# A change to a kernel

A Trainium2 kernel in raw Bass for eight cores. Each change is traced through the code before it is run; then its result is given, and at the end why.

## The inputs

From the reference program:

~~~python
D_MODEL = 1024
BATCH = 8
SEQ = 8192
DEPTH = 1
EPS = 1e-6
D_FF = 2816
A_WIDTH = 1024
A_GROUPS = 8
A_GROUP_DIM = A_WIDTH // A_GROUPS
A_CHUNK = 128
B_HEADS = 4
B_KEY_DIM = D_MODEL // 2
B_VAL_DIM = D_MODEL
B_HEAD_K = B_KEY_DIM // B_HEADS
B_HEAD_V = B_VAL_DIM // B_HEADS
B_GATE_RANK = 16
B_GATE_TAU = 16.0
B_CHUNK = 64
IN_SIZES = (A_WIDTH, A_WIDTH,
            B_KEY_DIM, B_KEY_DIM,
            B_VAL_DIM, B_VAL_DIM,
            B_GATE_RANK,
            2 * D_MODEL)
D_IN = sum(IN_SIZES)
kernel_name = "hybrid_gmlp_gla_macaron_block"
def setup_inputs(seed: int = 0) -> dict:
    key = jax.random.key(seed)
    ks = iter(jax.random.split(key, 32))
    L = DEPTH
    def w(shape, fan_in):
        return jax.random.normal(next(ks), shape, jnp.float32) * fan_in ** -0.5
    def gain(shape):
        return 1.0 + 0.1 * jax.random.normal(next(ks), shape, jnp.float32)
    def small(shape, scale):
        return scale * jax.random.normal(next(ks), shape, jnp.float32)
    return {
        "x": jax.random.normal(next(ks), (BATCH, SEQ, D_MODEL), jnp.float32),
        "ffn1_norm": gain((L, D_MODEL)),
        "ffn1_w_in": w((L, D_MODEL, 2 * D_FF), D_MODEL),
        "ffn1_w_out": w((L, D_FF, D_MODEL), D_FF),
        "mix_norm": gain((L, D_MODEL)),
        "w_in": w((L, D_MODEL, D_IN), D_MODEL),
        "b_gate": small((L, 2 * D_MODEL), 0.1),
        "a_ln_gain": gain((L, A_WIDTH)),
        "a_ln_bias": small((L, A_WIDTH), 0.02),
        "a_w_s": w((L, A_GROUPS, A_CHUNK, A_CHUNK), A_CHUNK),
        "a_b_s": gain((L, A_GROUPS, A_CHUNK)),
        "b_w_alpha": w((L, B_GATE_RANK, B_KEY_DIM), B_GATE_RANK),
        "b_b_alpha": small((L, B_KEY_DIM), 0.5),
        "b_head_norm": gain((L, B_HEADS, B_HEAD_V)),
        "w_proj_a": w((L, A_WIDTH, D_MODEL), A_WIDTH),
        "w_proj_b": w((L, B_VAL_DIM, D_MODEL), B_VAL_DIM),
        "w_o": w((L, D_MODEL, D_MODEL), D_MODEL),
        "ffn2_norm": gain((L, D_MODEL)),
        "ffn2_w_in": w((L, D_MODEL, 2 * D_FF), D_MODEL),
        "ffn2_w_out": w((L, D_FF, D_MODEL), D_FF),
        "final_norm": gain((D_MODEL,)),
    }
~~~

## The kernel

This version passes the check below. Parts that the changes do not touch are left out, as marked.

~~~python
import bisect
import numpy as np
from contextlib import ExitStack
import concourse.bass as bass
import concourse.mybir as mybir
from concourse.bass_utils import run_bass_kernel_spmd
F32 = mybir.dt.float32
BF16 = mybir.dt.bfloat16
AF = mybir.ActivationFunctionType
ALU = mybir.AluOpType
D = 1024
DFF = 2816
NF = DFF // 128
T = 512
# ... lines 15 to 19 left out
NRING = 5
# ... lines 21 to 31 left out
class Op:
    __slots__ = ("eng", "fn", "deps", "idx", "signal", "sigidx", "dma", "sem", "semval",
                 "cost", "lat", "tab", "dcost", "order", "start", "end", "alloc", "pts", "prio")
class Prog:
    ENGS = ("pe", "act", "dve", "pool", "sp")
    SEM_NS = 90
    AHEAD = {"pe": 200, "act": 30, "dve": 30, "pool": 30, "sp": 400}
# ... lines 39 to 44 left out
    def add(self, eng, fn, reads=(), writes=(), dma_sem=None, cost=100, lat=0, tab=None, dcost=0,
            alloc=(), after=(), prio=None):
        i = len(self.ops)
        deps = set(after)
        for k in reads:
            w = self.lw.get(k)
            if w is not None:
                deps.add(w)
        for k in writes:
            w = self.lw.get(k)
            if w is not None:
                deps.add(w)
            r = self.rd.get(k)
            if r:
                deps.update(r)
        for k in writes:
            self.lw[k] = i
            self.rd[k] = []
        for k in reads:
            if k in self.rd:
                self.rd[k].append(i)
            else:
                self.rd[k] = [i]
        deps.discard(i)
        op = Op()
        op.eng, op.fn, op.deps, op.idx = eng, fn, deps, i
        op.signal, op.sigidx = False, -1
        op.dma = dma_sem is not None
        op.sem, op.semval = dma_sem, 0
        op.cost, op.lat, op.tab, op.dcost = cost, lat, tab, dcost
        op.order = -1
        op.start = op.end = 0
        op.alloc = list(alloc)
        op.pts = {k for k in list(reads) + list(writes) if isinstance(k, PT)}
        op.prio = i if prio is None else prio
        for p in op.pts:
            p.ops.append(i)
            p.left += 1
        self.ops.append(op)
        return i
    def schedule(self):
        ops = self.ops
        n = len(ops)
        succ = [[] for _ in range(n)]
        left = [0] * n
        for op in ops:
            left[op.idx] = len(op.deps)
            for d in op.deps:
                succ[d].append(op.idx)
# ... lines 94 to 113 left out
        allocs = [h for h in heads if ops[h[1]].alloc]
# ... lines 115 to 118 left out
        while done < n:
# ... lines 120 to 127 left out
            for e in self.ENGS:
                if e in cache:
                    pick = cache[e]
                else:
# ... lines 132 to 136 left out
                    for pr, j in ready[e]:
                        if pr > cap and (e != "pool" or not ops[j].dma or pr > edge + self.DMA_AHEAD):
                            continue
                        s, banks = max(t, rt[j]), None
                        if e == "pe":
                            k = len(ops[j].alloc)
# ... lines 143 to 145 left out
                            if k:
                                s, banks = max(s, fb[k + spare - 1][0]), [b for _, b in fb[:k]]
# ... lines 148 to 160 left out
            for p, b in zip(op.alloc, banks or ()):
# ... lines 162 to 172 left out
            if op.dma:
# ... lines 174 to 179 left out
            order[e].append(op)
# ... lines 181 to 196 left out
    def finalize(self):
        ops = self.ops
        self.schedule()
        for e in self.ENGS:
            for op in self.order[e]:
                if op.dma:
# ... lines 203 to 205 left out
        for op in ops:
            keep = set()
            for d in op.deps:
# ... lines 209 to 211 left out
                keep.add(d)
# ... lines 213 to 217 left out
        seen = {e: {x: 0 for x in self.ENGS} for e in self.ENGS}
        clock = {}
        for op in self.seq:
            known = seen[op.eng]
            need = {}
            keep = set()
            for d in sorted(op.deps, key=lambda i: -pos[i]):
                o = ops[d]
                if o.dma:
                    keep.add(d)
# ... lines 228 to 232 left out
            for e, (v, d) in need.items():
                if any(clock[d2].get(e, 0) >= v for e2, (v2, d2) in need.items() if e2 != e):
                    continue
                keep.add(d)
# ... lines 237 to 241 left out
            for d in keep:
                if not ops[d].dma:
                    ops[d].signal = True
            c = dict(known)
            if not op.dma:
# ... lines 247 to 255 left out
    def emit(self, nc, es):
# ... lines 257 to 259 left out
        for e in self.ENGS:
            n = self.sig_cnt[e] // EPOCH + 1
            eng_sems[e] = [es.enter_context(nc.semaphore(f"e_{e}_{k}")) for k in range(n)]
        dma_sems = {name: es.enter_context(nc.semaphore(f"d_{name}")) for name in self.dma_cnt}
        block = es.enter_context(nc.Block())
        def run(engname, e):
            waited = {}
            table = None
            tail = {op.sem for op in self.order["sp"][-2:]}
# ... lines 269 to 273 left out
            for k, op in enumerate(self.order[engname]):
                if engname == "sp" and k == len(self.order["sp"]) - 2:
                    close([name for name in self.dma_cnt if name not in tail])
                need = {}
                for d in op.deps:
                    o = ops[d]
                    if o.dma:
# ... lines 281 to 299 left out
                if op.dma:
# ... lines 301 to 303 left out
            if engname == "sp":
                close(list(self.dma_cnt))
        @block.tensor
        def _(e):
            run("pe", e)
        @block.scalar
        def _(e):
            run("act", e)
        @block.vector
        def _(e):
            run("dve", e)
        @block.gpsimd
        def _(e):
            run("pool", e)
        @block.sync
        def _(e):
            run("sp", e)
# ... lines 321 to 325 left out
def build_nc(n_tok=SEQ):
    assert n_tok % T == 0
    n_pass = n_tok // T
# ... lines 329 to 331 left out
    def dram_in(name, shape):
        return nc.dram_tensor(name, list(shape), F32, kind="ExternalInput").ap()
    x_d = dram_in("x", (n_pass, 8, 128, T))
    w_src = {
        "f1i": dram_in("w_f1i", (11, 128, 4096)),
# ... lines 337 to 341 left out
    wst2_d = dram_in("w_f1s", (2, 4, 128, 1024))
    walr_d = dram_in("walr", (128, 256))
    cols_d = dram_in("cols", (128, 96))
# ... lines 345 to 348 left out
    y_d = nc.dram_tensor("y", [n_pass, 8, 128, T], F32, kind="ExternalOutput").ap()
    x2_d = nc.dram_tensor("s_x2", [8, 128, T], F32, kind="Internal").ap()
    w_scr = {k: nc.dram_tensor("s_" + k, list(v.shape[:-1]) + [v.shape[-1] + 64], BF16,
                               kind="Internal").ap()[:, :, 0:v.shape[-1]] for k, v in w_src.items()}
    def sb(name, shape, dt):
        return es.enter_context(nc.sbuf_tensor("sb_" + name, list(shape), dt))
    layout = [("x0", 16), ("x1", 16), ("h0", 8), ("h1", 8), ("B", 22), ("u", 8), ("mt", 8), ("vb", 8),
# ... lines 356 to 363 left out
    class Buf:
        def __init__(self, start, dt, chunk, shift=0):
            self.g, self.dt, self.n = at_g[start] + shift if isinstance(start, str) else start, dt, chunk
            self.size = chunk * (4 if dt is F32 else 2) // 1024
        def ap(self, c=0, k=1):
            if self.dt is F32:
                o = self.g * 256 + c * self.n
                return arena[:, o:o + k * self.n]
            o = self.g * 512 + c * self.n
            return arena_b[:, o:o + k * self.n]
        def key(self, c=0, k=1):
            a = self.g + c * self.size
            return [("A", i) for i in range(a, a + k * self.size)]
    X = [Buf("x0", F32, T), Buf("x1", F32, T), Buf("EE", F32, T)]
    H = [Buf("h0", BF16, T), Buf("h1", BF16, T), Buf("u", BF16, T, 44)]
    BB = [Buf("B", BF16, T), Buf("u", BF16, T), Buf("u", BF16, T, 22)]
    XR = Buf("u", F32, T, 44)
    WST = [Buf("u", F32, 1024, 22), Buf("EE", F32, 1024)]
    TMP = Buf("B", F32, T, 16)
    G = Buf("B", F32, 1024)
    Gh = Buf("B", F32, 512)
    U = Buf("u", BF16, T)
    MT = Buf("mt", BF16, T)
    V = Buf("vb", BF16, 512)
    OGT = Buf("og", BF16, T)
    EE = Buf("EE", F32, T)
    OG = Buf("EE", BF16, 1024)
    AT = Buf("at", F32, T)
    SQ = Buf("sq", F32, T)
    ACC = Buf("acc", F32, T)
    SQB = Buf("sqb", BF16, T)
    SQ0, SQ1 = Buf("u", BF16, T), Buf("u", F32, T, 8)
    ALR = Buf("alr", BF16, T)
    RS = [Buf("rstd", F32, T), Buf("tabA", F32, T), Buf("tabA", F32, T, 2)]
    RH = Buf("h1", F32, T, 6)
# ... lines 399 to 403 left out
    RING = [Buf(at_g["ring"] + 8 * i, BF16, 4096) for i in range(NRING)]
# ... lines 405 to 408 left out
    ones_b = sb("ones_b", (128, 128), BF16)
    smask = sb("smask", (128, T), F32)
    cols = sb("cols", (128, 96), F32)
# ... lines 412 to 414 left out
    CN_F1, CN_MX, CN_F2, CN_FIN, CN_BG, CN_HG = 0, 8, 16, 24, 32, 48
# ... lines 416 to 426 left out
    def pa(p, a=0, z=512):
        return ps[p.bank][:, a:z]
# ... lines 429 to 439 left out
    def pe(items, reads, writes, n=512, start=True, stop=True, alloc=(), after=()):
        items = [(o, list(pp)) for o, pp in items]
        k = sum(len(pp) for _, pp in items)
        def fn(e):
            ins = None
            for o, pp in items:
                m = len(pp)
                oa = o()
                for i, (l, r) in enumerate(pp):
                    ins = e.matmul(oa, l, r, start=start and i == 0, stop=stop and i == m - 1)
            return ins
        return P.add("pe", fn, reads, writes, cost=c_mm(n, k), lat=PE_LAT, alloc=alloc, after=after)
    def act(fn, reads, writes, n=512, k=1, tab=None, cost=None, after=()):
        return P.add("act", fn, reads, writes, cost=cost or c_act(n, k), lat=75, tab=tab, after=after)
    def dve(fn, reads, writes, n=512, k=1, fast=1, after=()):
        return P.add("dve", fn, reads, writes, cost=c_dve(n, k, fast), lat=90, after=after)
    def pool(fn, reads, writes, cost):
        return P.add("pool", fn, reads, writes, cost=cost, lat=60)
    DMA_PLAIN, DMA_CAST = 1 / 335.0, 1 / 280.0
    def dma(eng, out, in_, reads, writes, sem, nbytes, cast=False, after=()):
        return P.add(eng, lambda e: e.dma_start(out=out, in_=in_), reads, writes, dma_sem=sem,
                     cost=550 if eng == "pool" else 60, dcost=nbytes * (DMA_CAST if cast else DMA_PLAIN),
                     after=after)
    bg = []
    def step(n=1):
        for _ in range(min(n, len(bg))):
# ... lines 466 to 468 left out
    seen = set()
    casts = []
    def next_slot():
        slot = state["wcnt"] % NRING
        state["wcnt"] += 1
        return slot
    def stream(kind, j, after=(), dst=None, store=True):
        src, scr = w_src[kind][j], w_scr[kind][j]
        n = src.shape[-1]
        slot = next_slot() if dst is None else None
        buf, q = (RING[slot], f"{slot}") if dst is None else (dst, f"e{dst.g}")
        d = buf.ap()[:, 0:n]
        if (kind, j) not in seen:
            seen.add((kind, j))
            dma("pool", d, src, [], buf.key(), f"wc{q}", 128 * n * 4, cast=True, after=after)
            if store:
                dma("sp", scr, d, buf.key(), [("scr", kind, j)], f"ws{q}", 128 * n * 2)
        else:
            dma("sp", d, scr, [("scr", kind, j), ("scr", kind, j, 0)], buf.key(), f"w{q}", 128 * n * 2, after=after)
        return slot if dst is None else dst
    def stream_staged(kind, j, hook=None, at=1):
        slot = next_slot()
        loads = []
        del casts[:]
        seen.add((kind, j))
        for g in range(4):
            loads.append(dma("sp", WST[j].ap(g), wst2_d[j, g], [], WST[j].key(g),
                             f"wst{j}{g}", 524288))
            kk = Buf(RING[slot].g, BF16, 1024).key(g)
            casts.append(act(lambda e, g=g: e.copy(out=RING[slot].ap()[:, g * 1024:(g + 1) * 1024], in_=WST[j].ap(g)),
                             WST[j].key(g), kk, n=1024))
            if g == at and hook:
                hook()
        return slot, loads
    def store_w(slot, kind, j, after=()):
        dma("sp", w_scr[kind][j], RING[slot].ap(), RING[slot].key(), [("scr", kind, j)], f"ws{slot}", 1048576,
            after=after)
    def convert(name, after):
        i = MW[name]
        seen.add(("mw", i))
        dma("pool", w_scr["mw"][i], w_src["mw"][i], [], [("scr", "mw", i)], f"cv{i}", 2097152, cast=True, after=after)
    def convert_p(j, after):
        i = MW[f"p{j}"]
        seen.add(("mw", i))
# ... lines 513 to 515 left out
        dma("pool", scr[:, 0:2048], src[:, 0:2048], [], [("scr", "mw", i, 0)], f"pc{j}", 1048576, cast=True,
            after=after)
        dma("sp", pst.ap(), src[:, 2048:4096], [], pst.key(), f"ps{j % 2}", 1048576, after=after if j < 2 else ())
        for kc in range(8):
            act(lambda e, kc=kc: e.activation(
                out=half.ap()[:, kc * 256:(kc + 1) * 256], in_=pst.ap()[:, kc * 256:(kc + 1) * 256],
                func=AF.Copy, scale=cols[:, CN_HG + kc:CN_HG + kc + 1]),
                pst.key() + [("cols",)], half.key(), n=256)
        dma("sp", scr[:, 2048:4096], half.ap(), half.key(), [("scr", "mw", i)], f"pw{j % 2}", 524288)
    def stream_p(j):
        i = MW[f"p{j}"]
        slot = next_slot()
        seen.add(("mw", i))
        src = w_src["mw"][i]
        half = Buf(RING[slot].g, BF16, 2048)
        pst = Buf("B", F32, 2048, 8 * (j % 2))
        dma("pool", half.ap(0), src[:, 0:2048], [], half.key(0), f"pc{slot}", 1048576, cast=True,
            after=state["hold"])
        dma("sp", pst.ap(), src[:, 2048:4096], [], pst.key(), f"ps{j % 2}", 1048576, after=state["hold"])
        def scale(e):
            ins = None
            for kc in range(8):
                ins = e.tensor_scalar(out=half.ap(1)[:, kc * 256:(kc + 1) * 256],
                                      in0=pst.ap()[:, kc * 256:(kc + 1) * 256],
                                      scalar1=cols[:, CN_HG + kc:CN_HG + kc + 1], scalar2=1.0,
# ... lines 541 to 545 left out
    def mws(name):
        new = ("mw", MW[name]) not in seen
        if name[0] == "p":
            slot = stream_p(int(name[1])) if new else stream("mw", MW[name])
            return slot, RING[slot].ap().rearrange("p (g k n) -> p g k n", g=2, k=8)
        slot = stream("mw", MW[name], after=state["hold"] if new and name != "g0" else ())
        return slot, wview(slot, 8, 512)
    def wview(slot, k, n):
        return RING[slot].ap()[:, 0:k * n].rearrange("p (k n) -> p k n", k=k)
    def v(fn, r, w, n=512):
        return dve(fn, r, w, n=n)
    def setup0():
        v(lambda e: e.memset(ones_b[:], 1.0), [], [("ones",)])
        v(lambda e: e.memset(negh, -0.5), [], [("negh",)], n=8)
        v(lambda e: e.memset(neg16, -0.5), [], [("negh",)], n=16)
        act(lambda e: e.activation(out=small[:, 176:180], in_=negh, func=AF.Exp), [("negh",)], [("warm",)],
            n=4, tab=TAB_EXP)
    def setup():
# ... lines 564 to 569 left out
        dma("sp", u_st, umask_d, [], k_u, "c2", 65536)
        dma("sp", walr_st, walr_d, [], k_w, "c3", 131072)
        dma("sp", wal_st, wal_d, [], k_wal, "c4", 262144)
        dma("sp", wst_st, wst_d, [], k_ws, "c5", 524288)
        dma("sp", bs_st, bs_d, [], k_bs, "c6", 524288)
# ... lines 575 to 608 left out
        for part in range(3):
# ... lines 610 to 612 left out
            for half in range(2):
                pe([(lambda p=pp[half]: pa(p), [(ones_b[:], hi[:, half * 512:(half + 1) * 512])])],
                   [("ones",)] + k_hi, [pp[half]], start=part == 0, stop=part == 2,
                   alloc=[pp[half]] if part == 0 else ())
        def tabf(e):
            ins = None
            for g in range(8):
                ins = e.scalar_tensor_tensor(
                    out=TABA.ap()[:, g * 128:(g + 1) * 128], in0=pa(pp[g // 4], (g % 4) * 128, (g % 4 + 1) * 128),
                    scalar=cols[:, CN_LB + g:CN_LB + g + 1], in1=bs_st[:, g * 128:(g + 1) * 128],
                    op0=ALU.mult, op1=ALU.add)
# ... lines 624 to 628 left out
    NSETS = [([0, 1, 2, 3], ACC), ([0, 1], ACC), ([2], Buf("sq", F32, T, 6)), (range(7), ACC)]
    def norm_sq(b, c, ns=0, quick=False, after=(), late=()):
        tiles, acc = NSETS[ns]
        i = tiles[c % len(tiles)]
        buf = SQ1 if ns == 3 else SQ
        sq, ksq = (acc.ap(), acc.key()) if c == 0 else (buf.ap(i), buf.key(i))
        act(lambda e: e.activation(out=sq, in_=X[b].ap(c), func=AF.Square), X[b].key(c), ksq, after=after)
        if c > 0:
            o, ko = (SQB.ap(), SQB.key()) if c == 7 and quick else (acc.ap(), acc.key())
            dve(lambda e: e.tensor_tensor(out=o, in0=acc.ap(), in1=sq, op=ALU.add), acc.key() + ksq, ko, after=late)
# ... lines 639 to 643 left out
    def norm_head(r=0, ns=0, quick=False):
        if not quick:
            acc = NSETS[ns][1]
            dve(lambda e: e.tensor_reduce(out=nrm[:, 0:16], in_=acc.ap().rearrange("p (b t) -> p b t", t=32),
                                          axis=mybir.AxisListType.X, op=ALU.add, apply_transpose=True),
# ... lines 649 to 655 left out
            dve(lambda e: e.tensor_reduce(out=nrm[0:32, 64:80],
                                          in_=nrm[0:32, 0:64].rearrange("p (q b) -> p b q", q=4),
                                          axis=mybir.AxisListType.X, op=ALU.add),
                [("nrm", 0), ("nrm", 1)], [("nrm", 2)], n=64)
            sm = nrm[0:32, 64:80]
            pool(lambda e: e.tensor_scalar(out=sm, in0=sm, scalar1=1.0 / D, scalar2=EPS, op0=ALU.mult, op1=ALU.add),
# ... lines 662 to 674 left out
        pe([(lambda: pa(p), [(ones_b[:], SQB.ap())])], [("ones",)] + SQB.key(), [p], alloc=[p])
        rstd_of(p, r)
    def norm_finish(b, cn, hb=None, r=0, ns=0, quick=False):
        def one(c):
            src = X[b].ap(c)
            dst, key = (src, X[b].key(c)) if hb is None else (H[hb].ap(c), H[hb].key(c))
            dve(lambda e: e.scalar_tensor_tensor(
                out=dst, in0=src, scalar=cols[:, cn + c:cn + c + 1], in1=RS[r].ap(), op0=ALU.mult, op1=ALU.mult),
                X[b].key(c) + RS[r].key() + [("cols",)], key, n=560)
        return [lambda: norm_head(r, ns, quick)] + [lambda c=c: one(c) for c in range(8)]
    def raw_in(b, cn, hb, c, eng):
        g = cols[:, cn + c:cn + c + 1]
        if eng == "act":
            act(lambda e: e.activation(out=H[hb].ap(c), in_=X[b].ap(c), func=AF.Copy, scale=g),
                X[b].key(c) + [("cols",)], H[hb].key(c), n=560)
        else:
            return dve(lambda e: e.tensor_scalar(out=H[hb].ap(c), in0=X[b].ap(c), scalar1=g, scalar2=1.0,
                                                 op0=ALU.mult, op1=ALU.mult),
                       X[b].key(c) + [("cols",)], H[hb].key(c), fast=1.7)
    def load_x(p, b=None, src=None, after=(), cc=range(8), q="sp"):
        b = p % 2 if b is None else b
        last = None
        for c in cc:
            s_ = x_d[p, c] if src is None else src[c]
            last = dma(q, X[b].ap(c), s_, [] if src is None else [("x2s", c)], X[b].key(c), f"x{b}{c}",
                       128 * T * 4, after=after)
        return last
    def store_y(p, c, after=()):
        b = p % 2
        dma("sp", y_d[p, c], X[b].ap(c), X[b].key(c), [("y", b, c)], f"y{b}{c}", 128 * T * 4, after=after)
    def dense(p, pairs, wkeys, keys, cuts=None):
        cuts = [0] + list(cuts or []) + [len(pairs)]
        for a, z in zip(cuts[:-1], cuts[1:]):
            kk = [k for x in keys[a:z] for k in x]
            last = pe([(lambda a=a, z=z: pa(p), pairs[a:z])], wkeys + kk, [p], start=a == 0, stop=z == len(pairs),
                      alloc=[p] if a == 0 else ())
        return last
    def HK(hb):
        return [H[hb].key(c) for c in range(8)]
    def ffn_evict(ba, bb, B, c, r, late=False):
        i = next_at()
        if r is None:
            act(lambda e: e.activation(out=AT.ap(i), in_=pa(ba), func=AF.Silu), [ba], AT.key(i), tab=TAB_SILU)
            dve(lambda e: e.tensor_tensor(out=B.ap(c), in0=pa(bb), in1=AT.ap(i), op=ALU.mult),
                [bb] + AT.key(i), B.key(c))
            return
        dve(lambda e: e.tensor_tensor(out=AT.ap(i), in0=pa(ba), in1=RS[r].ap(), op=ALU.mult),
            [ba] + RS[r].key(), AT.key(i))
        act(lambda e: e.activation(out=AT.ap(i), in_=AT.ap(i), func=AF.Silu), AT.key(i), AT.key(i), tab=TAB_SILU)
        if late:
            dve(lambda e: e.tensor_tensor(out=B.ap(c), in0=pa(bb), in1=AT.ap(i), op=ALU.mult),
                [bb] + AT.key(i), B.key(c))
            return
        i2 = next_at()
        dve(lambda e: e.tensor_tensor(out=AT.ap(i2), in0=pa(bb), in1=RS[r].ap(), op=ALU.mult),
            [bb] + RS[r].key(), AT.key(i2))
        dve(lambda e: e.tensor_tensor(out=B.ap(c), in0=AT.ap(i), in1=AT.ap(i2), op=ALU.mult),
            AT.key(i) + AT.key(i2), B.key(c))
    def ffn_in(hb, slot, j, B, r=None, late=False):
        W = RING[slot].ap().rearrange("p (g k n) -> p g k n", g=4, k=8)
        wk = Buf(RING[slot].g, BF16, 1024)
        last = None
        for jj in range(2):
            tiles = []
            for g in (2 * jj, 2 * jj + 1):
                p = PT()
                last = dense(p, [(W[:, g, kc, :], H[hb].ap(kc)) for kc in range(8)], wk.key(g), HK(hb))
                tiles.append(p)
# ... lines 743 to 757 stand in the diff
        return last
    def ffn_row(slot, m, B, cut=True):
        W = slot.ap()[:, 0:NF * 128].rearrange("p (k n) -> p k n", k=NF)
        p = PT()
        last = dense(p, [(W[:, kc, :], B.ap(kc)) for kc in range(NF)], slot.key(), [B.key(c) for c in range(NF)],
                     ((14, 18, 20, 21) if m == 0 else (18,) if m == 1 else None) if cut else None)
        return p, last
    def ffn_out(b, slot, m, B, ns=0, quick=False, scale=None):
        p, last = ffn_row(RING[slot], m, B, ns == 0)
        if scale is not None:
            dve(lambda e: e.tensor_tensor(out=pa(p), in0=pa(p), in1=scale.ap(), op=ALU.mult), [p] + scale.key(), [p])
        dve(lambda e: e.scalar_tensor_tensor(
            out=X[b].ap(m), in0=pa(p), scalar=0.5, in1=X[b].ap(m), op0=ALU.mult, op1=ALU.add),
            [p] + X[b].key(m), X[b].key(m))
        norm_sq(b, m, ns, quick)
        return last
    def ffn_out2(slot, m, B):
        i = m % 4
        dma("sp", XR.ap(i), x_d[2, m], [], XR.key(i), f"xr{i}", 262144)
        p, last = ffn_row(RING[slot], m, B, False)
        dve(lambda e: e.scalar_tensor_tensor(
            out=XR.ap(i), in0=pa(p), scalar=0.5, in1=XR.ap(i), op0=ALU.mult, op1=ALU.add),
            [p] + XR.key(i), XR.key(i))
        dma("sp", x2_d[m], XR.ap(i), XR.key(i), [("x2s", m)], f"xs{i}", 262144)
        return last
    def ffn(b, hb, kin, kout, hooks=None):
        hooks = hooks or {}
        for j in range(11):
            ffn_in(hb, stream(kin, j), j, BB[0])
        flush()
        for m in range(8):
            ffn_out(b, stream(kout, m), m, BB[0])
            if m in hooks:
                hooks[m]()
    def ffn_last(b, hb):
        for j in range(11):
            (ffn_in_wide if j == 0 else ffn_in)(hb, stream("f2i", j), j, BB[0], 0)
        sl = [RING[stream("f2o", m)] if m < 5 else stream("f2o", m, dst=Buf("u", BF16, 4096, 8 * (m - 5)))
              for m in range(8)]
        YT = Buf("u", F32, T, 24)
        yl = y_d[n_pass - 1].rearrange("c p n -> (c p n)")
        def piece(a, z):
            n = z - a
            end = z == T
            ph = PT()
            for m in range(8):
# ... lines 804 to 806 left out
                for k0, k1 in zip(cuts[:-1], cuts[1:]):
                    pe([(lambda p=p: pa(p, 0, n), [(W[:, kc, :], BB[0].ap(kc)[:, a:z]) for kc in range(k0, k1)])],
                       sl[m].key() + [k for c in range(k0, k1) for k in BB[0].key(c)], [p], n=n,
                       start=k0 == 0, stop=k1 == NF, alloc=[p] if k0 == 0 else ())
                xs = X[b].ap(m)[:, a:z]
                kx = [("xp", m, a)]
                dve(lambda e, p=p, xs=xs: e.scalar_tensor_tensor(
                    out=xs, in0=pa(p, 0, n), scalar=0.5, in1=xs, op0=ALU.mult, op1=ALU.add),
                    [p] + X[b].key(m), kx, n=n)
# ... lines 816 to 822 left out
                if end and m > 5:
                    sq, ksq = Buf("sq", BF16, T).ap(m)[:, 0:n], Buf("sq", BF16, T).key(m)
# ... lines 825 to 828 left out
                    if m == 6:
                        pe([(lambda: pa(ph, 0, n), [(ones_b[:], SQB.ap()[:, 0:n])])], [("ones",)] + SQB.key(), [ph],
                           n=n, alloc=[ph], stop=False)
                    pe([(lambda: pa(ph, 0, n), [(ones_b[:], sq)])], [("ones",)] + ksq, [ph], n=n, start=False,
# ... lines 833 to 839 left out
                if m > 0:
                    t, kt_ = (SQB.ap()[:, 0:n], SQB.key()) if m == (5 if end else 7) else (ACC.ap()[:, 0:n],
                                                                                                   ACC.key())
                    dve(lambda e, t=t, oi=oi: e.tensor_tensor(out=t, in0=ACC.ap()[:, 0:n], in1=oi, op=ALU.add),
                        ACC.key() + ko, kt_, n=n)
                gain("act" if end else "pool")
            if not end:
                pe([(lambda: pa(ph, 0, n), [(ones_b[:], SQB.ap()[:, 0:n])])], [("ones",)] + SQB.key(), [ph], n=n,
                   alloc=[ph])
# ... lines 849 to 853 left out
            def scaled(m, k):
                src = X[b].ap(m, k).rearrange("p (c n) -> p c n", c=k)[:, :, a:z]
# ... lines 856 to 864 left out
            for h in range(2):
                o = 1024 * a + 512 * n * h
                dma("sp", yl[o:o + 512 * n].rearrange("(p c) -> p c", p=128),
# ... lines 868 to 871 left out
    def decay_alr(hb):
        p = PT()
        def fn(e):
            ins = None
            for kc in range(8):
                j = kc % 4
                ins = e.matmul(ps[p.bank][32 * j:32 * j + 32, :], walr[:, kc, :], H[hb].ap(kc),
                               start=kc < 4, stop=kc >= 4, tile_position=(0, 32 * j))
            return ins
        P.add("pe", fn, [("walr",)] + [k for x in HK(hb) for k in x], [p], cost=640, lat=PE_LAT, alloc=[p])
# ... lines 882 to 884 left out
        for q in range(1, 4):
            o, ko = (t, AT.key(i)) if q < 3 else (ALR.ap()[0:32, :], [("alr", 0)] + ALR.key())
            dve(lambda e, q=q, o=o: e.tensor_tensor(out=o, in0=pa(p)[32 * q:32 * q + 32, :], in1=t, op=ALU.add),
# ... lines 888 to 894 left out
        decay_ps[:] = [PT() for _ in range(4)]
        pp = list(decay_ps)
# ... lines 897 to 903 left out
        return lambda: P.add("pe", heads, ALR.key() + [("wal4",)], pp, cost=430, lat=PE_LAT, alloc=pp)
    decay_ps = []
    def decay_head(h, par):
# ... lines 907 to 913 left out
        dve(lambda e: e.tensor_tensor_scan(out=E2, data0=smask[:], data1=AT.ap(i), initial=0.0,
                                           op0=ALU.mult, op1=ALU.add),
# ... lines 916 to 929 left out
    def feat(slot, W, lo, hb):
        p = PT()
        dense(p, [(W[:, kc, lo:lo + 128], H[hb].ap(kc)) for kc in range(8)], RING[slot].key(), HK(hb))
        return p
    def tok(slot, W, s, hb):
        p = PT()
        dense(p, [(H[hb].ap(kc)[:, s * 128:(s + 1) * 128], W[:, kc, :]) for kc in range(8)],
              RING[slot].key(), HK(hb))
        return p
    def mix_k(hb):
        slot, W = mws("k")
        for h in range(4):
# ... lines 942 to 944 left out
            if h % 2 == 1:
                state["tk"] = P.add("sp", lambda e, h=h: e.dma_start_transpose(
# ... lines 947 to 950 left out
        slot, W = mws("q")
# ... lines 952 to 957 left out
    def scores(s):
        tk = slice(s * 128, (s + 1) * 128)
        p = PT()
        pe([(lambda h=h: pa(p, h * 128, (h + 1) * 128), [(MT.ap(4 + h)[:, tk], MT.ap(h)[:, tk])]) for h in range(4)],
           MK + MQ, [p], n=128, alloc=[p])
# ... lines 963 to 965 left out
    def state_step(s, par):
# ... lines 967 to 969 left out
        for hp in range(2):
            p = PT()
            pe([(lambda h=h, p=p: pa(p, (h % 2) * 256, (h % 2) * 256 + 256),
                 [(KTv[:, h, s, :], V.ap(2 * s + h // 2)[:, (h % 2) * 256:(h % 2) * 256 + 256])])
                for h in (2 * hp, 2 * hp + 1)], KT.key(hp) + V.key(2 * s + hp), [p], n=256, alloc=[p])
            def up(e, hp=hp, p=p):
                ins = None
                for h in (2 * hp, 2 * hp + 1):
                    a = (h % 2) * 256
                    ins = e.scalar_tensor_tensor(out=R.ap(hp)[:, a:a + 256], in0=R.ap(hp)[:, a:a + 256],
                                                 scalar=dp[:, 4 * h + sp_:4 * h + sp_ + 1],
                                                 in1=pa(p, a, a + 256), op0=ALU.mult, op1=ALU.add)
# ... lines 982 to 1001 left out
    def mix_vb(hb, par):
        sl = [mws("vb0"), mws("vb1")]
        for s in range(NSUB):
            for half in range(2):
                p = tok(*sl[half], s, hb)
                act(lambda e, s=s, half=half, p=p: e.copy(out=V.ap(2 * s + half), in_=pa(p)),
# ... lines 1008 to 1013 left out
    def rsqrt_small(ap, mul, add, n, keys):
        pool(lambda e: e.tensor_scalar(out=ap, in0=ap, scalar1=mul, scalar2=add, op0=ALU.mult, op1=ALU.add),
# ... lines 1016 to 1018 left out
    def layer_norm(s):
        bn, mvv, _ = st(s)
# ... lines 1021 to 1052 left out
    def out_chunk(s):
        tk = slice(s * 128, (s + 1) * 128)
        _, _, ss = st(s)
# ... lines 1056 to 1058 left out
        for hp in range(2):
            pe([(lambda h=h: o_ap(h), [(SC.ap(s)[:, h * 128:(h + 1) * 128],
# ... lines 1061 to 1063 left out
               SC.key(s) + V.key(2 * s + hp) + SBF.key(s) + MQ, [po[hp]], n=256, alloc=[po[hp]])
# ... lines 1065 to 1082 left out
        t = P.add("sp", lambda e: e.dma_start_transpose(out=OGTv[:, :, tk], in_=OG.ap(s)), OG.key(s),
# ... lines 1084 to 1086 left out
    def spatial(m):
        p = PT()
        pe([(lambda s=s: pa(p, s * 128, (s + 1) * 128), [(Uv[:, m, s * 128:(s + 1) * 128], WsTm[:, m, :])])
            for s in range(NSUB)], U.key(m) + [("WsTm",)], [p], n=128, alloc=[p])
        tmp = EE.ap(4 + m % 2)
        dve(lambda e: e.scalar_tensor_tensor(
# ... lines 1093 to 1095 left out
            op0=ALU.mult, op1=ALU.add), [p, ("cols",)] + TABA.key(), EE.key(4 + m % 2), n=560)
# ... lines 1097 to 1110 left out
    def mix_gate(hb, hooks=()):
        for j in range(4):
# ... lines 1113 to 1116 left out
            for jj in range(2):
# ... lines 1118 to 1129 left out
                dense(b4, [(Wp[:, 0, kc, jj * 128:(jj + 1) * 128], U.ap(kc)) for kc in range(8)],
                      RING[sp_].key(), [U.key(c) for c in range(8)], (4, 6, 7) if m == 0 else None)
                dve(lambda e, i1=i1, b4=b4, tb=tb: e.scalar_tensor_tensor(
                    out=TMP.ap(tb), in0=AT.ap(i1), scalar=1.0, in1=pa(b4), op0=ALU.add, op1=ALU.mult),
                    AT.key(i1) + [b4], TMP.key(tb))
                dense(b3, [(Wp[:, 1, kc, jj * 128:(jj + 1) * 128], OGT.ap(kc)) for kc in range(8)],
                      RING[sp_].key(), [OGT.key(c) for c in range(8)])
                dve(lambda e, i2=i2, b3=b3: e.scalar_tensor_tensor(
                    out=AT.ap(i2), in0=AT.ap(i2), scalar=1.0, in1=pa(b3), op0=ALU.add, op1=ALU.mult),
                    AT.key(i2) + [b3], AT.key(i2))
                dve(lambda e, i2=i2, tb=tb, m=m: e.tensor_tensor(
                    out=MT.ap(m), in0=TMP.ap(tb), in1=AT.ap(i2), op=ALU.add),
                    AT.key(i2) + TMP.key(tb), MT.key(m))
                step(1)
    def mix_out(b, hooks=(), raw=None):
        for g in range(2):
            slot, W = mws(f"wo{g}")
            for mi in range(4):
                m = 4 * g + mi
                p = PT()
                dense(p, [(W[:, kc, mi * 128:(mi + 1) * 128], MT.ap(kc)) for kc in range(8)],
                      RING[slot].key(), [MT.key(c) for c in range(8)], (6, 7) if m < 2 else None)
                dve(lambda e, m=m, p=p: e.scalar_tensor_tensor(
                    out=X[b].ap(m), in0=pa(p), scalar=0.5, in1=X[b].ap(m), op0=ALU.mult, op1=ALU.add),
                    [p] + X[b].key(m), X[b].key(m))
                norm_sq(b, m)
                if raw is not None:
                    raw_in(b, CN_F2, raw, m, "act")
                step(1)
                if m in hooks:
                    hooks[m]()
    later = []
    def decay_hooks(hb, par):
        return {1: lambda: later.append(decay_alr(hb)), 2: lambda: (later.pop()(), decay_head(0, par)), 3: lambda: decay_head(1, par),
# ... lines 1164 to 1182 stand in the diff
        for c in (0, 1, 2, 3, 7):
            pe([(lambda: pa(p), [(ones_b[:], SQ0.ap(c))])], [("ones",)] + SQ0.key(c), [p], start=c == 0, stop=c == 7,
               alloc=[p] if c == 0 else (), after=raws[c:c + 1])
        rstd_of(p, 0)
        load_x(1, cc=range(5))
# ... lines 1188 to 1199 stand in the diff
        slot[4] = stream("f1i", 4, after=[cast2], store=False)
        lx[2] = load_x(2, 2, after=[cast2])
        ffn_in(0, slot[1], 1, BB[0], 0, True)
        ffn_in(1, slot[1], 1, BB[1], 1, True)
        order = [(b, j) for j in (2, 3, 4) for b in (0, 1)] + [(2, j) for j in range(5)] + [
            (b, j) for j in range(5, 11) for b in range(3)]
        names = ["k", "q", "vb0", "vb1", "va0", "va1", "r0", "r1", "u0", "u1"]
        for b, j in order:
            if (b, j) == (2, 0):
                flush()
            if j not in slot:
                slot[j] = stream("f1i", j)
            e = ffn_in(b, slot[j], j, BB[b], b if b < 2 else None, True)
            if b == 1 and j == 2:
                bg.extend([(lambda c=c, e=e: [norm_sq(2, i, 0, after=[e]) for i in (c, c + 1)]) for c in (0, 2, 4, 6)])
                bg.extend(norm_finish(2, CN_F1, 2, 2))
            if (b, j) in ((2, 0), (2, 1), (1, 2), (1, 3), (1, 4)):
                store_w(slot[j], "f1i", j, after=[e])
            if b == 0 and j >= 3:
                convert(names.pop(0), [e])
        pool(lambda e: e.tensor_copy(out=RH.ap(), in_=RS[1].ap()), RS[1].key(), RH.key(), 1000)
        setup()
        slot = {}
        for t in range(11):
            for b, m in ((2, t - 3), (0, t), (1, t - 1)):
                if not 0 <= m < 8:
                    continue
                if m not in slot:
                    slot[m] = stream("f1o", m)
                if b < 2:
                    e = ffn_out(b, slot[m], m, BB[b], 1 + b, b == 0, (RS[0], RH)[b])
                else:
                    e = ffn_out2(slot[m], m, BB[b])
                if b == 0 and m in (1, 4):
# ... lines 1234 to 1245 left out
    def shared_f2(fin):
        load_x(2, 2, x2_d)
        slot = {}
        for b, j in [(0, 0), (0, 1), (1, 0), (1, 1)] + [(b, j) for j in range(2, 11) for b in range(2)]:
# ... lines 1250 to 1253 left out
            if (b, j) == (0, 4):
                bg.extend([(lambda c=c: norm_sq(2, c)) for c in range(8)])
            if (b, j) == (1, 10):
                bg.extend(norm_finish(2, CN_MX, 0))
            ffn_in(b, slot[j], j, BB[b])
        slot = {}
        hooks = decay_hooks(0, 0)
        for t in range(9):
            for b, m in ((0, t), (1, t - 1)):
# ... lines 1263 to 1266 left out
                ffn_out(b, slot[m], m, BB[b], 1 + b)
# ... lines 1268 to 1282 left out
    for p in range(n_pass):
# ... lines 1284 to 1295 left out
        if p > 2 and not last:
            load_x(p + 1)
# ... lines 1298 to 1300 left out
        if p == 2 and not last:
            load_x(p + 1, after=va)
        r = mix_r(hm, b)
        if p == 2:
            load_x(2, 0, x2_d, after=r)
        mix_u(hm)
        if p > 1 and not last:
            bg.extend([(lambda c=c, b=b: (norm_sq(1 - b, c), norm_sq(1 - b, c + 1))) for c in range(0, 8, 2)])
            bg.extend([lambda: None] + norm_finish(1 - b, CN_F1, h1))
        if p == 0:
            mix_gate(hm, {3: lambda: later.append(decay_alr(1))})
# ... lines 1312 to 1329 left out
        ffn(1 - b, h1, "f1i", "f1o")
# ... lines 1331 to 1337 left out
def _colmat(v):
    v = np.asarray(v, np.float32).reshape(-1, 128)
    return v.T
def _tiles(w, cols):
    w = w[:, cols]
    k = w.shape[0] // 128
    return w.reshape(k, 128, -1).transpose(1, 0, 2).reshape(128, -1)
def make_in_maps(inputs, n_tok=SEQ, n_cores=8):
    f = lambda k: np.ascontiguousarray(np.asarray(inputs[k], np.float32))
    n_pass = n_tok // T
    ar = np.arange
    cols = np.zeros((128, 96), np.float32)
# ... lines 1350 to 1352 left out
    cols[:, 24:32] = _colmat(f("final_norm"))
    cols[:, 32:48] = _colmat(f("b_gate")[0])
    cols[:, 48:56] = _colmat(f("b_head_norm")[0].reshape(-1))
    cols[:, 60] = EPS
    cols[:, 61] = 1.0
    cols[:, 64:72] = _colmat(f("a_ln_gain")[0])
    cols[:, 72:80] = _colmat(f("a_ln_bias")[0])
    cols[:, 80:84] = _colmat(f("b_b_alpha")[0])
    wst = np.ascontiguousarray(f("a_w_s")[0].transpose(2, 0, 1)).reshape(128, 1024)
    bs = np.ascontiguousarray(np.broadcast_to(f("a_b_s")[0].reshape(1, 1024), (128, 1024)))
    wal = np.zeros((4, 32, 512), np.float32)
    wal[:, 0:16] = f("b_w_alpha")[0]
    def ffn_in(w):
        return np.stack([np.concatenate([_tiles(w, o + 128 * (2 * j + jj) + ar(128)) for jj in range(2)
                                         for o in (0, DFF)], axis=1) for j in range(11)])
    def ffn_out(w):
        return np.stack([_tiles(w, np.r_[128 * m:128 * m + 128]) for m in range(8)])
    win = f("w_in")[0]
    wpa, wpb, wo = f("w_proj_a")[0], f("w_proj_b")[0], f("w_o")[0]
    starts = {"u0": C_U, "u1": C_U + 512, "va0": C_VA, "va1": C_VA + 512, "q": C_Q, "k": C_K,
              "vb0": C_VB, "vb1": C_VB + 512, "r0": C_R, "r1": C_R + 512}
    mix = []
    for name in MW_NAMES:
        if name in starts:
            mix.append(_tiles(win, starts[name] + ar(512)))
        elif name[0] == "g":
            j = int(name[1])
            mix.append(_tiles(win, np.r_[C_G + 256 * j:C_G + 256 * j + 256,
                                         C_G + 1024 + 256 * j:C_G + 1024 + 256 * j + 256]))
        elif name[0] == "p":
            j = int(name[1])
            c = 256 * j + ar(256)
            mix.append(np.concatenate([_tiles(wpa, c), _tiles(wpb, c)], axis=1))
        else:
# ... lines 1387 to 1393 stand in the diff
        "walr": np.ascontiguousarray(np.concatenate(
            [_tiles(win, C_ALR + ar(16)).reshape(128, 8, 16), np.zeros((128, 8, 16), np.float32)],
            axis=2).reshape(128, 256)),
        "cols": cols, "wst": wst, "bs_bc": bs, "wal4": wal.reshape(128, 512),
        "umask": np.triu(np.ones((128, 128), np.float32)),
    }
    x = f("x")
    maps = []
    for c in range(n_cores):
# ... lines 1403 to 1408 stand in the diff
    outs = []
    for y in ys:
        y = np.array(y, np.float32)
        flat, last = y[-1].reshape(-1), np.empty((8, 128, T), np.float32)
        for a, z in ((0, 256), (256, 416), (416, 512)):
            last[:, :, a:z] = flat[1024 * a:1024 * z].reshape(2, 128, 4, z - a).transpose(0, 2, 1, 3).reshape(8, 128, z - a)
        y[-1] = last
        outs.append(y.transpose(0, 3, 1, 2).reshape(n_tok, D))
    return np.stack(outs, axis=0)
_NC_CACHE = {}
def kernel(**inputs):
    n_tok = SEQ
    if n_tok not in _NC_CACHE:
        _NC_CACHE[n_tok] = build_nc(n_tok)
    nc = _NC_CACHE[n_tok]
    in_maps = make_in_maps(inputs, n_tok, 8)
    res = run_bass_kernel_spmd(nc, in_maps, core_ids=list(range(8)))
    return unpack([r["y"] for r in res.results], n_tok)
~~~

## The check

Each version is built for the chip and then run in the instruction-level simulator with its race detector on. The run must end, and the outputs must be finite and agree with the reference within bounds. A version can fail by a data race, a semaphore race, a deadlock, NaN or inf, wrong values, a read of memory that it has not written, or a refusal by the build. The simulator fills memory that was never written with NaN and refuses most reads of bytes that still belong to an earlier tile.

## Change 1, to the kernel above

~~~diff
--- before.py
+++ after.py
@@ -743,15 +743,18 @@
             ffn_evict(tiles[0], tiles[1], B, 2 * j + jj, r, late)
             step(1)
         return last
-    def ffn_in_wide(hb, slot, j, B, r=None, late=False):
+    def ffn_in_wide(hb, slot, j, B, r=None, late=False, chunks=False, fill=None):
         W = RING[slot].ap().rearrange("p (g k n) -> p g k n", g=4, k=8)
         tiles = [PT() for _ in range(4)]
         last = None
         for kc in range(8):
             for g in range(4):
                 last = pe([(lambda g=g: pa(tiles[g]), [(W[:, g, kc, :], H[hb].ap(kc))])],
-                          Buf(RING[slot].g, BF16, 1024).key(g) + H[hb].key(kc), [tiles[g]],
-                          start=kc == 0, stop=kc == 7, alloc=[tiles[g]] if kc == 0 else ())
+                          ([("w0", kc)] if chunks else []) + H[hb].key(kc) +
+                          (Buf(RING[slot].g, BF16, 1024).key(g) if kc == 7 or not chunks else []),
+                          [tiles[g]], start=kc == 0, stop=kc == 7, alloc=[tiles[g]] if kc == 0 else ())
+            if fill:
+                fill(kc)
         for jj in range(2):
             ffn_evict(tiles[2 * jj], tiles[2 * jj + 1], B, 2 * j + jj, r, late)
             step(1)
@@ -1164,19 +1167,34 @@
                 4: lambda: decay_head(2, par), 5: lambda: decay_head(3, par)}
     def shared_f1():
         lx = [0, 0, 0]
-        dma("pool", cols[:], cols_d, [], [("cols",)], "c0", 50000)
-        load_x(0, cc=range(4), q="act")
+        dma("act", cols[:], cols_d, [], [("cols",)], "c0", 50000)
+        xf = x_d[0].rearrange("c p n -> (c p n)")
+        for q in range(3):
+            dma("act", X[0].ap(2 * q, 2), xf[131072 * q:131072 * q + 131072].rearrange("(p n) -> p n", p=128), [],
+                X[0].key(2 * q, 2), f"x0{2 * q}", 524288)
+        load_x(0, cc=[6], q="act")
         setup0()
         warm = PT()
-        pe([(lambda: pa(warm, 0, 128), [(ones_b[:], ones_b[:])]) for _ in range(95)], [("ones",)], [warm], n=180,
-           alloc=[warm])
-        slot = {0: stream_staged("f1i", 0)[0]}
-        lx[0] = load_x(0, cc=range(4, 8))
-        raws = [raw_in(0, CN_F1, 0, c, "dve") for c in range(8)]
+        def idle(n, after=()):
+            pe([(lambda: pa(warm, 0, 128), [(ones_b[:], ones_b[:])]) for _ in range(n)], [("ones",)], [warm], n=180,
+               alloc=() if after else [warm], after=after)
+        idle(72)
+        slot = {0: next_slot()}
+        seen.add(("f1i", 0))
+        w0 = RING[slot[0]]
+        for q in range(4):
+            dma("sp", WST[0].ap(q), wst2_d[0, q], [], WST[0].key(q), f"wst0{q}", 524288)
+            for k in (2 * q, 2 * q + 1):
+                casts.append(act(lambda e, q=q, k=k: e.copy(
+                    out=w0.ap().rearrange("p (g k n) -> p g k n", g=4, k=8)[:, :, k, :],
+                    in_=WST[0].ap(q).rearrange("p (k g n) -> p k g n", g=4, k=2)[:, k % 2]),
+                    WST[0].key(q), [("w0", k)] + [("A", w0.g + 2 * g + k // 4) for g in range(4)]))
+        lx[0] = load_x(0, cc=[7])
+        first, raws = list(casts), [raw_in(0, CN_F1, 0, c, "dve") for c in range(8)]
         p = PT()
         for c in range(8):
             act(lambda e, c=c: e.activation(out=SQ0.ap(c), in_=X[0].ap(c), func=AF.Square), X[0].key(c), SQ0.key(c),
-                after=casts[c:c + 1])
+                after=first[c:c + 1])
         for c in range(5, 8):
             dve(lambda e, c=c: e.tensor_tensor(out=SQ0.ap(c), in0=SQ0.ap(c - 1), in1=SQ0.ap(c), op=ALU.add),
                 SQ0.key(c - 1, 2), SQ0.key(c), after=raws[c:c + 1], fast=1.7)
@@ -1188,12 +1206,12 @@
         def rest():
             lx[1] = load_x(1, cc=range(5, 8))
         slot[1], loads = stream_staged("f1i", 1, rest, 0)
-        raws = [raw_in(1, CN_F1, 1, c, "dve") for c in range(8)]
-        ffn_in_wide(0, slot[0], 0, BB[0], 0, True)
+        early, raws = raws, [raw_in(1, CN_F1, 1, c, "dve") for c in range(8)]
+        ffn_in_wide(0, slot[0], 0, BB[0], 0, True, True, lambda k: idle(4, [early[k], first[k]]) if k < 4 else None)
         for c in range(8):
-            norm_sq(1, c, 3, True, late=raws[7:])
+            norm_sq(1, c, 3, True, late=[raws[min(c + 4, 7)]])
         norm_head(1, 3, True)
-        ffn_in_wide(1, slot[0], 0, BB[1], 1, True)
+        ffn_in_wide(1, slot[0], 0, BB[1], 1, True, True)
         slot[2] = stream("f1i", 2, after=[loads[1]], store=False)
         cast2 = P.lw[RING[slot[2]].key()[0]]
         slot[3] = stream("f1i", 3, after=[loads[3]], store=False)
@@ -1387,7 +1405,9 @@
             mix.append(_tiles(wo, 512 * int(name[2]) + ar(512)))
     wf1 = ffn_in(f("ffn1_w_in")[0])
     shared = {
-        "w_f1i": wf1, "w_f1s": np.ascontiguousarray(wf1[0:2].reshape(2, 128, 4, 1024).transpose(0, 2, 1, 3)),
+        "w_f1i": wf1, "w_f1s": np.stack([
+            wf1[0].reshape(128, 4, 4, 2, 128).transpose(2, 0, 3, 1, 4).reshape(4, 128, 1024),
+            wf1[1].reshape(128, 4, 1024).transpose(1, 0, 2)]),
         "w_f1o": ffn_out(f("ffn1_w_out")[0]),
         "w_mix": np.stack(mix),
         "w_f2i": ffn_in(f("ffn2_w_in")[0]), "w_f2o": ffn_out(f("ffn2_w_out")[0]),
@@ -1403,6 +1423,7 @@
         m = dict(shared)
         m["x"] = np.ascontiguousarray(
             x[c, :n_tok, :].reshape(n_pass, T, 8, 128).transpose(0, 2, 3, 1))
+        m["x"][0, 0:6] = m["x"][0, 0:6].reshape(3, 2, 128, T).transpose(0, 2, 1, 3).reshape(6, 128, T)
         maps.append(m)
     return maps
 def unpack(ys, n_tok=SEQ):
~~~

### Trace

1. The hunks in order.
 - `ffn_in_wide` gains `chunks` and `fill`. With `chunks`, a matmul reads `("w0", kc)`, and reads the ring slot's `("A", i)` keys only at `kc == 7`.
 - `shared_f1` moves `cols` from the pool queue to the act queue. It loads x chunks 0 to 5 as three double transfers under `x00`, `x02`, `x04`, chunk 6 on act and chunk 7 on sp. One 95-matmul warmup becomes `idle(72)`, and slot 0 is filled by eight casts from `WST[0]`.
 - The first wide call gets `fill`, adding four `idle(4, ...)`. `late` in `norm_sq(1, ...)` changes, and the second wide call uses `chunks`.
 - The host re-lays `w_f1s[0]`, and x pass 0 chunks 0 to 5.

2. Are the host and device layouts of the weights the same? `wf1[0]` holds 4096 columns as (g, k, n) = (4, 8, 128): four `_tiles` of 8x128 concatenated. `reshape(128, 4, 4, 2, 128)` gives (p, g, q, k2, n), and `transpose(2, 0, 3, 1, 4)` gives (q, p, k2, g, n), stored as (4, 128, 1024). The device views `WST[0].ap(q)` as `"p (k g n) -> p k g n", g=4, k=2` and takes `[:, k % 2]`, a [128, 4, 128] block for k = 2q + k%2. The output `[:, :, k, :]` is also [128, 4, 128]. For k=5: q=2, k2=1, original k = 2*2+1 = 5. For k=7: q=3, k2=1. `wf1[1].reshape(128, 4, 1024).transpose(1, 0, 2)` equals the old second half, and the stack is (2, 4, 128, 1024) as `wst2_d` declares. This closes.

3. Is x pass 0 consistent? The host's `reshape(3, 2, 128, T).transpose(0, 2, 1, 3)` stores (q, p, c2, n). The right side is copied by the second reshape, because the transposed array is not viewable, so the assignment does not overwrite its own source. The device takes 131072 elements from `131072 * q` as 128 rows of 1024: row p holds chunk 2q, then chunk 2q+1. `X[0].ap(2 * q, 2)` starts at g*256 + 2q*512 and runs 1024 floats, so chunk 2q lands first. For q=2 the elements are 262144 to 393215, chunks 4 and 5. Chunks 6 and 7 keep the old layout. The other printed loads of x name pass 1, pass 2 or `p + 1` with p at least 2, so none rereads pass 0. The keys `X[0].key(2 * q, 2)` cover four 1 KiB units, exactly the bytes written.

4. Can a wait on `x02` be met by a different increment? Chunks 2 and 3 both wait for the first transfer's 16. The next `x02` DMA is a later `load_x` into X[0] chunk 2, which depends on that chunk's last writer and readers, and these come after the first 16. The Trainium skill's DMA page says only the full 16 means all bytes landed, and warns about two DMAs in flight on one semaphore; here the second is issued only after the first has completed. Values are assigned in lines 203-205, which are left out, inside a loop over `ENGS`; act precedes sp there, so the early act transfers come before the sp ones in that walk. Chunks 1, 3 and 5 meet their own semaphore first at a later load, which is ordered by the keys. Closed.

5. Is `cols` on the act queue legal and ordered? It is F32 to F32, so it needs no casting queue. It writes `("cols",)`, and `raw_in` reads that key before using the gain. Closed.

6. The casts. Cast k writes `("w0", k)` and `w0.g + 2 * g + k // 4` for four g. A unit is 512 bf16 elements; column g*1024 + k*128 lies in unit 2g + k//4, so for k=3, g=1 column 1408 lies in unit 2, and for k=7, g=3 column 3968 lies in unit 7. The keys are right. Casts 0-3 share units and are chained as write after write on ACT, a strict FIFO. The last writer of each unit is cast 3 or 7, so a later `store_w(slot[0], ...)` and `ffn_in(2, slot[0], 0, ...)` through the `A` keys follow all eight.

7. Can matmul kc=0 race with cast 1? Of the eight casts it waits only for cast 0, through `("w0", 0)`. It reads W[:, g, 0, :], columns g*1024 to g*1024+127. Cast 1 writes g*1024+128 to g*1024+255. The bytes are disjoint, although the strided write spans over the read's range. Nothing printed shows the detector's treatment of strides. The kernel's `scaled` reads a strided `[:, :, a:z]` view of X in a code path where other column pieces are written under separate `xp` keys, which points to exact accounting but does not prove it. A small residual risk remains.

8. Is a later overwrite of slot 0 held back by the matmuls that omit `A` reads? For each g, kc=7 reads `Buf(...).key(g)`, two units that are the whole g block. That op follows kc 0 to 6 for the same g through the PT key, and the skill says matmuls complete in program order. A later writer of those units waits for the kc=7 reader of every g. The third use of slot 0 reads the `A` keys in full. Closed.

9. Names and lists. `casts` starts as `[]`, and its only other append and its only printed clear are inside `stream_staged`, first called for slot 1, so it is empty at its first append. `first` is a copy of eight entries made before that clear, so `first[k]` stays valid. In `early, raws = raws, [...]` the right side is built first, and `early` holds the eight `raw_in(0, ...)` indices, because the dve branch returns the index. The sum matmuls use `raws` before the rename. `seen.add(("f1i", 0))` keeps the later path as before.

10. The idle matmuls. `idle(72)` allocates `warm`; the later calls pass `alloc=()` and still name `[warm]` as a write, so `op.pts` counts them and `left` covers them. The bank is therefore meant to stay taken until the fourth idle; the release lines are left out. Each matmul is start and stop on ones, with no reader. The demand is warm, the norm tile `p` and four wide tiles: six of eight banks. Could idle k cycle with the wide matmuls? It needs `early[k]` and `first[k]`, a DVE and an ACT op that depend on loads, casts and `cols` only. Neither waits on PE. The next norm tile makes seven, and further wide tiles wait for evictions that need `RS[0]`, which comes from `p`, already allocated. No cycle.

11. Buffers behind the reordered `late`. `norm_sq(1, c, 3, ...)` uses `SQ1` tiles 1 to 6 and 0, units u+8 to u+21; `SQ0` is u+0 to u+7 and `WST[0]` is u+22 to u+37. They are disjoint. The additions carry `acc` and `sq` keys, so `late` affects order only; `raws[min(c + 4, 7)]` for c=0 is unused, for c=1 is 5, for c=7 is 7. Those ops depend on X[1] loads that do not wait for the norm.

12. Calls: `ffn_in_wide(0, slot[0], 0, BB[0], 0, True, True, lambda ...)` binds `r=0`, `late`, `chunks` and `fill`. `ffn_last` passes neither new argument and gets the same reads in a different list order.

13. Weighing: no fault was found. The riskiest access is a matmul reading slot 0 while later casts write it; `("w0", kc)` together with the disjoint columns closes it. The remaining risk is the detector's stride handling and unseen scheduler lines. The forecast is a pass.

Verdict before the run: it passes the check (chance of passing: 86 in 100).

### Result

The version passed the check. It also gave the right result on a Trainium2 chip.

## Why change 1 passed

A near version read memory that it had not written, or went out of bounds:

~~~text
RuntimeError: Attempt to read data for sbuf tensor sb_arena (id: 6) accessed memory that's uninitialized
~~~

From that version to this one:

~~~diff
--- before.py
+++ after.py
@@ -744,5 +744,5 @@
             step(1)
         return last
-    def ffn_in_wide(hb, slot, j, B, r=None, late=False, fill=None):
+    def ffn_in_wide(hb, slot, j, B, r=None, late=False, chunks=False, fill=None):
         W = RING[slot].ap().rearrange("p (g k n) -> p g k n", g=4, k=8)
         tiles = [PT() for _ in range(4)]
@@ -751,5 +751,6 @@
             for g in range(4):
                 last = pe([(lambda g=g: pa(tiles[g]), [(W[:, g, kc, :], H[hb].ap(kc))])],
-                          [("w0", kc)] + (Buf(RING[slot].g, BF16, 1024).key(g) if kc == 7 else []) + H[hb].key(kc),
+                          ([("w0", kc)] if chunks else []) + H[hb].key(kc) +
+                          (Buf(RING[slot].g, BF16, 1024).key(g) if kc == 7 or not chunks else []),
                           [tiles[g]], start=kc == 0, stop=kc == 7, alloc=[tiles[g]] if kc == 0 else ())
             if fill:
@@ -1181,12 +1182,12 @@
         slot = {0: next_slot()}
         seen.add(("f1i", 0))
-        wk = RING[slot[0]].g
+        w0 = RING[slot[0]]
         for q in range(4):
             dma("sp", WST[0].ap(q), wst2_d[0, q], [], WST[0].key(q), f"wst0{q}", 524288)
             for k in (2 * q, 2 * q + 1):
                 casts.append(act(lambda e, q=q, k=k: e.copy(
-                    out=RING[slot[0]].ap().rearrange("p (g k n) -> p g k n", g=4, k=8)[:, :, k, :],
+                    out=w0.ap().rearrange("p (g k n) -> p g k n", g=4, k=8)[:, :, k, :],
                     in_=WST[0].ap(q).rearrange("p (k g n) -> p k g n", g=4, k=2)[:, k % 2]),
-                    WST[0].key(q), [("w0", k)] + [("A", wk + 2 * g + k // 4) for g in range(4)]))
+                    WST[0].key(q), [("w0", k)] + [("A", w0.g + 2 * g + k // 4) for g in range(4)]))
         lx[0] = load_x(0, cc=[7])
         first, raws = list(casts), [raw_in(0, CN_F1, 0, c, "dve") for c in range(8)]
@@ -1207,9 +1208,9 @@
         slot[1], loads = stream_staged("f1i", 1, rest, 0)
         early, raws = raws, [raw_in(1, CN_F1, 1, c, "dve") for c in range(8)]
-        ffn_in_wide(0, slot[0], 0, BB[0], 0, True, lambda k: idle(4, [early[k], first[k]]) if k < 4 else None)
+        ffn_in_wide(0, slot[0], 0, BB[0], 0, True, True, lambda k: idle(4, [early[k], first[k]]) if k < 4 else None)
         for c in range(8):
             norm_sq(1, c, 3, True, late=[raws[min(c + 4, 7)]])
         norm_head(1, 3, True)
-        ffn_in_wide(1, slot[0], 0, BB[1], 1, True)
+        ffn_in_wide(1, slot[0], 0, BB[1], 1, True, True)
         slot[2] = stream("f1i", 2, after=[loads[1]], store=False)
         cast2 = P.lw[RING[slot[2]].key()[0]]
~~~

The easiest break is when the casts look up their destination. `P.add` only stores each cast's lambda as `op.fn`; it runs at emission, long after `shared_f1` has executed `slot = {}` and refilled it with `stream("f1o", m)`. In this version `w0 = RING[slot[0]]` is fixed at trace time, and both the output and the `("A", w0.g + 2 * g + k // 4)` keys use it. The eight casts therefore write the same ring slot that `ffn_in_wide` captured in `W`.

The near version wrote `out=RING[slot[0]].ap()` inside the lambda, while its keys used `wk`, fixed earlier. At emission `slot[0]` names the slot of `f1o` tile 0. The printed streams take eleven slots before it, which gives 11 % 5 = 1 if no unprinted line takes one. The declared slot 0 then received nothing, and the first wide matmul likely made the reported uninitialised read of `sb_arena`; the message does not name the instruction. The rule is Python's late binding of closures; the rebinding `slot = {}` is in the printed code.

The `chunks` lines close a separate hazard. Without them the call in `ffn_last` would order seven of its eight `kc` steps by the old `("w0", kc)` writers, not by the DMA of its own slot. That hazard was not run on its own.

The trace in hindsight. The forecast was right. Steps 6 to 8 decided it: key units, disjoint columns per `kc`, and the `A` reads at `kc == 7`, all of which recount correctly. The trace never asked when the cast lambdas read their destination; step 9 checks rebinding of `casts` and `raws` only, so the line `w0 = RING[slot[0]]` was passed over. Step 12 does cover the default of `chunks` in `ffn_last`. The pass settles step 7's doubt about strided spans for the simulator's detector on this kernel. Step 4 leaned on unprinted semaphore values and step 10 on unprinted bank release; step 7's reading of `scaled` was a guess.

To carry over. When a change adds deferred lambdas that name a buffer through a variable, check whether that variable is rebound before emission, and that the captured address and the declared dependency keys come from the same fixed object.
